# A change to a kernel

A Trainium2 kernel in raw Bass. Each change is traced through the code before it is run; then its result is given, and at the end why.

## The inputs

From the reference program:

~~~python
D_MODEL = 1024
BATCH = 1
SEQ = 256
DEPTH = 2
MOBA_HEADS = 8
HEAD_DIM = 64
MOBA_BLOCK = 256
MOBA_TOPK = 3
MOBA_Q_CHUNK = 16
MLA_HEADS = 8
MLA_Q_LORA = 384
MLA_KV_LORA = 256
MLA_NOPE = 64
MLA_ROPE = 32
MLA_V = 64
ROPE_THETA = 10000.0
DIFF_HEADS = 4
DIFF_QK = 64
DIFF_V = 2 * DIFF_QK
PLE_DIM = 256
Q_BLOCK = 128
NORM_EPS = 1e-5
NEG = -1e30
MOBA_W = MOBA_HEADS * HEAD_DIM
MLA_W = MLA_HEADS * MLA_V
DIFF_W = DIFF_HEADS * DIFF_V
DIFF_QK_W = DIFF_HEADS * 2 * DIFF_QK
IN_SIZES = (MOBA_W, MOBA_W, MOBA_W, MOBA_W,
            MLA_Q_LORA, MLA_KV_LORA, MLA_ROPE, MLA_W,
            DIFF_QK_W, DIFF_QK_W, DIFF_W, DIFF_W)
IN_WIDTH = sum(IN_SIZES)
N_BRANCH = 3
ALPHA = (2 * DEPTH) ** 0.25
BETA = (8 * DEPTH) ** -0.25
D_MIX = D_MODEL
GROUP_DIM = 64
W_A = D_MIX // 4
W_SSD = D_MIX // 2
W_CONF = D_MIX - W_A - W_SSD
A_CONV = 3
SSD_HEAD_DIM = 64
SSD_HEADS = W_SSD // SSD_HEAD_DIM
SSD_GROUPS = 2
SSD_STATE = 128
SSD_CONV = 4
SSD_CHUNK = 128
CONF_KERNEL = 31
def setup_inputs(seed=0):
    out = dict(first_inputs(seed))
    for name, value in second_inputs(seed + 1).items():
        if name != "x":
            out[name + "_2"] = value
    return out
def setup_inputs(seed=0):
    import zlib
    import numpy as np
    out = dict(_drawn_inputs(seed))
    spreads = {}
    factors = {'mla_q_norm_g': 8.0,
     'mla_kv_norm_g': 8.0,
     'diff_lambda': 2.862,
     'diff_subln_g': 8.0,
     'b_merge': 8.0,
     'conf_ln_g_2': 4.339,
     'conf_ln_b_2': 5.741,
     'norm_final_2': 8.107,
     'conv_ssd_b_2': 3.349,
     'ssd_norm_w_2': 3.432,
     'norm_ffn_2': 2.703}
    for name, (base, spread) in spreads.items():
        noise = np.random.default_rng([zlib.crc32(name.encode()), seed]).standard_normal(out[name].shape)
        drawn = base * np.exp(spread * noise) if base else spread * noise
        out[name] = __import__('jax').numpy.asarray(drawn.astype(out[name].dtype))
    for name, factor in factors.items():
        out[name] = (out[name] * factor).astype(out[name].dtype)
    return out
~~~

## The kernel

This version passes the check below. Parts that the changes do not touch are left out, as marked.

~~~python
from contextlib import ExitStack
import numpy as np
import concourse.bass as bass
from concourse import mybir
F32 = mybir.dt.float32
ACT = mybir.ActivationFunctionType
ALU = mybir.AluOpType
AX = mybir.AxisListType
P = 128
S = 256
TT = S // P
D = 1024
# ... lines 13 to 15 left out
HD = 64
# ... lines 17 to 22 left out
EXPERTS = 8
TOP = 2
# ... lines 25 to 35 left out
LOG_EXP = "natural_log_exp_and_others"
# ... lines 37 to 41 left out
C_IDENT, C_DIST, C_MASK, C_TRI, C_MASKT, C_ROT, C_COS, C_SIN, C_LAM, C_DESC, C_IOTA, C_END = (
# ... lines 43 to 86 left out
class Groups:
    def __init__(self, table, full, drained, banks=BANKS, own=None):
        self.names = [n for n, _ in table]
        self.owner = [o for _, o in table]
        self.bank = [(own or {}).get(n, i % banks) for i, n in enumerate(self.names)]
# ... lines 92 to 108 left out
        before = [i for i in range(g) if self.bank[i] == self.bank[g]]
# ... lines 110 to 171 left out
def build_kernel(nc, a, out):
    ctx = ExitStack()
    with ctx:
        def sb(name, shape, stack=ctx):
            return stack.enter_context(nc.sbuf_tensor(name, shape, F32))
        def sb_r(name, shape, stack=ctx):
            return stack.enter_context(nc.sbuf_tensor(name, shape, mybir.dt.float32r))
        def sem(name):
            return ctx.enter_context(nc.semaphore(name))
        def signal(name, per=0):
            return Signal(sem(name), per)
        bank = [ctx.enter_context(nc.psum_tensor(f"bank{i}", [P, 512], F32)) for i in range(8)]
# ... lines 184 to 189 left out
        cst = sb("cst", [P, C_END])
# ... lines 191 to 245 left out
        htokh = sb_r("h_tokens_high", [P, TT, D], m0)
# ... lines 247 to 268 left out
        chosen = sb("chosen", [P, TT, 8], m2)
        place = sb("place", [P, TT, 8], m2)
        place2 = sb("place2", [P, TT, 8], m2)
        router_w = sb("router_weights", [P, DT * 8], m2)
        over = sb("over", [P, 4, 8], m2)
        over_n = m2.enter_context(nc.sbuf_tensor("over_n", [P, 4], mybir.dt.int32))
# ... lines 275 to 299 left out
        pick = sb_r("pick", [P, 2, TT, S], m2)
# ... lines 301 to 413 left out
        OVER = TOP * S // (P + 1)
# ... lines 415 to 426 left out
        over_ready = signal("over_list_ready")
        def unit_used(eng, turn, m, s=0):
            eng.wait_ge(e_used.h, turn * UNITS_E + s * 6 + (m + 1))
        @block.sync
        def _(sp):
            sp.dma_start(cst[:, 0:P], a["cst"][:, 0:P]).then_inc(ident_in, 16)
            sp.dma_start(y[:, 0:DT, :].rearrange("p (t a) s -> p t (a s)", t=TT),
                         a["x"][0].rearrange("(t p) d -> p t d", p=P)).then_inc(x_in, 16)
            for layer in range(LAYERS):
                for u, (name, c0, cols, k) in enumerate(UNITS1[layer]):
# ... lines 437 to 440 left out
                    sp.dma_start(unit_view(u % RING, cols, k), dram.rearrange("(k p) n -> p k n", p=P)).then_inc(
                        landed[u % RING].h, 16)
                    if layer == 0 and u == RING - 1:
                        sp.dma_start(cst[:, P:], a["cst"][:, P:]).then_inc(cst_in, 16)
# ... lines 445 to 464 left out
            def expert(turn, e, ahead=None, done=0):
# ... lines 466 to 468 left out
                for j, (name, half) in enumerate(STEP_E):
# ... lines 470 to 485 left out
            for j, (name, half) in enumerate(STEP_E[2:]):
                load(0, 0, 6 + j, name, half, 0 if name == "moe_w_down_2" else 1)
            expert(0, 0, 1, done=1)
            with sp.Fori(1, EXPERTS - 1) as e:
                expert(e, e, e + 1)
            expert(EXPERTS - 1, EXPERTS - 1)
            sp.wait_ge(over_ready.h, 1)
            n_over = sp.value_load(over_n[0:1, 0:1], min_val=0, max_val=OVER)
            with sp.Fori(0, OVER) as k:
                with sp.If(n_over > k):
                    e = sp.value_load(over_n[0:1, bass.ds(k + 1, 1)], min_val=0, max_val=EXPERTS - 1)
                    for m in range(4):
                        load(k + EXPERTS, e, m, *FIRST_E[m], 0)
                    expert(k + EXPERTS, e)
# ... lines 500 to 525 left out
        PAIRS = EXPERTS // 2
# ... lines 527 to 530 left out
        rt_top, rt_exp, rt_mask, rt_place, htok_full, htok_ready, htokl_ready, x_done = (
# ... lines 532 to 542 left out
        def _(pe):
            owed = [None]
            def mm(dst, w, x, start, stop, share=False):
                ins = pe.matmul(dst, w, x, start=start, stop=stop, skip_group_check=share)
                if owed[0]:
                    ins.then_inc(owed[0].h, 1)
                    owed[0] = None
                return ins
            def split_project(b, slot, lo_at, x, count):
                wh, wl = (w[:, slot, :].rearrange("p (k n) -> p k n", n=S) for w in (whi, wlo))
                for t in range(2):
                    pe.wait_ge(lo_done.h, lo_at + t)
                    cols = slice(t * P, (t + 1) * P)
                    for kk in range(DT):
                        mm(views(b)[:, t, :], wh[:, kk, cols], x[0][:, kk, :], kk == 0, False)
                        mm(views(b)[:, t, :], wh[:, kk, cols], x[1][:, kk, :], False, False)
                        ins = mm(views(b)[:, t, :], wl[:, kk, cols], x[0][:, kk, :], False, kk == DT - 1)
                    ins.then_inc((used if t == 0 else count).h, 1)
            def split_project_first(b, slot, lo_at, x, count, wait_high, wait_low):
                wh, wl = (w[:, slot, :].rearrange("p (k n) -> p k n", n=S) for w in (whi, wlo))
                pe.wait_ge(lo_done.h, lo_at + 1)
                for kk in range(DT):
                    if kk % 2 == 0:
                        wait_high(kk // 2)
                    for t in range(2):
                        cols = slice(t * P, (t + 1) * P)
                        mm(views(b)[:, t, :], wh[:, kk, cols], x[0][:, kk, :], kk == 0 and t == 0, False, share=True)
                        mm(views(b)[:, t, :], wl[:, kk, cols], x[0][:, kk, :], False, False, share=True)
                for kk in range(DT):
                    if kk % 2 == 0:
                        wait_low(kk // 2)
                    for t in range(2):
                        ins = mm(views(b)[:, t, :], wh[:, kk, t * P:(t + 1) * P], x[1][:, kk, :], False,
                                 kk == DT - 1, share=True)
                        if kk == DT - 1:
                            ins.then_inc((used if t == 0 else count).h, 1)
            def split_half(b, half, slot, lo_at, x, count):
                wh, wl = (w[:, slot, :].rearrange("p (k n) -> p k n", n=512) for w in (whi, wlo))
                pe.wait_ge(lo_done.h, lo_at + half)
                for t in range(2):
                    cols = slice(half * S + t * P, half * S + (t + 1) * P)
                    for kk in range(4):
                        mm(views(b)[:, t, :], wh[:, kk, cols], x[0][:, kk, :], kk == 0, False)
                        mm(views(b)[:, t, :], wh[:, kk, cols], x[1][:, kk, :], False, False)
                        ins = mm(views(b)[:, t, :], wl[:, kk, cols], x[0][:, kk, :], False, kk == 3)
# ... lines 588 to 591 left out
            def split_values(b, slot, lo_at, x, count):
                wh, wl = (w[:, slot, :].rearrange("p (k n) -> p k n", n=S) for w in (whi, wlo))
                pe.wait_ge(lo_done.h, lo_at + 1)
                for t in range(TT):
                    rows = slice(t * P, (t + 1) * P)
# ... lines 597 to 601 left out
            def keep_busy(b, count):
                for _ in range(count):
                    pe.matmul(bank[b][:, :], zeros[:, 0:P], zeros[:, :], start=True, stop=True)
            pe.wait_ge(ones_set, 6)
            keep_busy(0, 22)
# ... lines 607 to 615 left out
            def layer_body(layer):
# ... lines 617 to 624 left out
                def take(cols, k):
# ... lines 626 to 628 left out
                    return unit_view(u % RING, cols, k)
# ... lines 630 to 649 left out
                def scores(n):
# ... lines 651 to 663 left out
                    def qk(m):
# ... lines 665 to 667 left out
                        part = slice(HD * (m % 2), HD * (m % 2) + HD)
                        return q[part, 2 * b + m // 2, :], q[part, 4 + 2 * b + m // 2, :]
# ... lines 670 to 708 left out
                for name, who in ORDER1:
# ... lines 710 to 752 left out
                    elif name[:1] == "r":
# ... lines 754 to 761 left out
                        mm(bank[b][0:MLA_D, 0:width], cst[0:MLA_D, C_ROT:C_ROT + MLA_D], src,
# ... lines 763 to 823 left out
            keep_busy(7, 10)
# ... lines 825 to 833 left out
            def take(cols, k):
                u = turn_to("plain")
                unit_wait(pe, first_units + u)
                return unit_view(u % RING, cols, k)
# ... lines 838 to 845 left out
            def route(j):
# ... lines 847 to 849 left out
                for kk in (2 * j, 2 * j + 1):
                    for t in range(TT):
                        ins = mm(bank[4][:, 8 * t:8 * t + 8], xT[:, kk, t * P:(t + 1) * P], wr_flat[:, kk, :],
                                 kk == 0 and t == 0, kk == DT - 1, share=True)
# ... lines 854 to 862 left out
            def mixer(m):
# ... lines 864 to 866 left out
                def project_out(j, tiles, last):
                    b = G2.index(f"wo{j}") % BANKS2
                    for n, kk in enumerate(tiles):
                        for t in range(2):
                            ins = mm(views(b)[:, t, :], outs[j][:, kk, t * P:(t + 1) * P], cat[:, kk, :],
                                     not last and n == 0 and t == 0, last and n == len(tiles) - 1, share=True)
# ... lines 873 to 887 left out
                def mean(name, src, tiles, t=0, width=D, wait_x=None):
                    b = G2.index(name) % BANKS2
                    for n, kk in enumerate(tiles):
# ... lines 891 to 894 left out
                for name, _ in ORDER2:
                    if name == "ms":
# ... lines 897 to 899 left out
                        keep_busy(7, 8)
# ... lines 901 to 908 left out
                    elif name == "acs":
# ... lines 910 to 912 left out
                        mm(bank[b][:, 0:8], cst[:, C_TRI:C_TRI + P], x[:, 0, :], True, True)
                        mm(bank[b][:, 8:16], cst[:, C_TRI + P:C_TRI + S], x[:, 0, :], True, False)
                        mm(bank[b][:, 8:16], cst[:, C_TRI:C_TRI + P], x[:, 1, :], False, True).then_inc(
                            full2.h, 1)
                    elif name[:3] == "acb":
# ... lines 918 to 921 left out
                        for t in range(2):
                            mm(views(b)[:, t, :], dtb[:, 0, 2 * j + t, :], cst[:, C_TRI:C_TRI + S], True, False)
                            ins = mm(views(b)[:, t, P:S], dtb[:, 1, 2 * j + t, :], cst[:, C_TRI:C_TRI + P],
# ... lines 925 to 994 left out
            def norm(n):
# ... lines 996 to 1002 left out
                if n < 3:
                    keep_busy(7, 4 if n == 1 else 14)
                if n > 1:
                    pe.wait_ge(nrm["h"].h, n - 1)
            def down(slot, lo_at, h_at, x):
                wh, wl = (w[:, slot, :].rearrange("p (k n) -> p k n", n=D) for w in (whi, wlo))
                for half in range(2):
# ... lines 1010 to 1012 left out
                    for t in range(half, DT, 2):
                        cols = slice(t * P, (t + 1) * P)
                        for kk in range(2):
                            mm(views(4 + t // 2)[:, half, :], wh[:, kk, cols], hfh[:, x, kk, :], False, False, share=True)
                            mm(views(4 + t // 2)[:, half, :], wh[:, kk, cols], hfl[:, x, kk, :], False, False, share=True)
                            ins = mm(views(4 + t // 2)[:, half, :], wl[:, kk, cols], hfh[:, x, kk, :], False, False,
                                     share=True)
# ... lines 1020 to 1042 left out
                    if u < 4:
                        split_project((u + 2) % 4, (q0 + u) % 2, lo_at, (hh, hl), ff_full)
                    else:
                        down((q0 + u) % 2, lo_at, jj * 2 + u, (u - 3) % 2)
            unit[0] += 6 * FF_LOOP
            splits[0] += 6 * FF_LOOP
            mixer(1)
# ... lines 1050 to 1076 stand in the diff
                pe.wait_ge(gates_in.h, gates_in.at(pair, half + 1))
                slots = slice(half * P, half * P + P)
                for t in range(TT):
                    pe.transpose(bank[5][:, t * P:(t + 1) * P], pick[:, buf, t, slots].bitcast(F32), ident)
                for t in range(TT):
                    ins = mm(bank[5][:, S:S + 2], pick[:, buf, t, slots].bitcast(F32), gsel[:, buf, t, :], t == 0,
                             t == TT - 1)
                ins.then_inc(put_full.h, 1)
            def combine(turn, js, banks):
                for j, b in zip(js, banks):
                    for t in range(2):
                        part = 2 * j + t
                        mm(views(b)[:, t, :], yeh[:, part * P:(part + 1) * P], put[:, :], True, False)
                        ins = mm(views(b)[:, t, :], yel[part // 4][:, (part % 4) * P:(part % 4 + 1) * P], put[:, :],
                                 False, True)
                    ins.then_inc(comb_full.h, 1)
            def x_of(side):
                buf, half = side
                slots = slice(half * P, half * P + P)
                return xgh[buf][:, :, slots], xgl[buf][:, :, slots]
# ... lines 1097 to 1109 left out
            def down_e(turn, m, half, s=0, first=False):
                wh, wl = (w[:, m % SPLITS_E, :].rearrange("p (k n) -> p k n", n=D) for w in (ewh, ewl))
                pe.wait_ge(eh_done.h, turn * UNITS_E + s * 6 + (m + 1))
                for kk in range(2):
                    for n in range(2):
                        cols = slice(n * 512, n * 512 + 512)
                        mm(bank[3 + n][:, :], hdTh[:, 2 * half + kk, :], wh[:, kk, cols], first and kk == 0, False,
                           share=True)
                        mm(bank[3 + n][:, :], hdTl[:, 2 * half + kk, :], wh[:, kk, cols], False, False, share=True)
                pe.wait_ge(el_done.h, turn * UNITS_E + s * 6 + (m + 1))
                for kk in range(2):
                    for n in range(2):
                        ins = mm(bank[3 + n][:, :], hdTh[:, 2 * half + kk, :], wl[:, kk, n * 512:n * 512 + 512],
                                 False, False, share=True)
# ... lines 1124 to 1192 left out
                    down_e(turn, 41, 0)
            def finish(turn):
                pe.wait_ge(comb.h, comb.at(turn, 0))
                pe.wait_ge(put_ready.h, put_ready.at(turn, 1))
                pe.wait_ge(ye_done.h, ye_done.at(turn, 1))
                combine(turn, (0, 1), (5, 6))
# ... lines 1199 to 1207 stand in the diff
            with pe.Fori(0, OVER) as k:
                with pe.If(n_over > k):
                    finish(k + (EXPERTS - 1))
                    pe.wait_ge(comb.h, comb.at(k + EXPERTS, 0))
                    first_step(k + EXPERTS, k + PAIRS, (0, 0))
                    expert(k + EXPERTS, k + PAIRS, (0, 0))
            finish(n_over + (EXPERTS - 1))
            for half in range(2):
                pe.wait_ge(comb.h, comb.at(n_over + (EXPERTS - 1), 2 * half + 2))
# ... lines 1217 to 1222 left out
        def _(act):
# ... lines 1224 to 1254 left out
            def drain(layer, name, dst, scale=1.0, rows=slice(0, P)):
# ... lines 1256 to 1272 left out
            def layer_body(layer):
# ... lines 1274 to 1281 left out
                def take_turned(n):
                    act.wait_ge(p_turned.h, p_turned.at(layer, n + 1))
                    maps = 2 if BATCHES[n][0] == "diff" else 4
                    for i, b in enumerate((4, 5, 6)):
# ... lines 1286 to 1300 left out
                def branch_high(n, c):
                    part = slice(4 * c, 4 * c + 4)
                    act.wait_ge(gated.h, gated.at(layer, n))
                    copy(yh[:, part, :], y[:, part, :]).then_inc(y_high.h, 1)
# ... lines 1305 to 1356 left out
                act.preload_act_table_set(LOG_EXP)
# ... lines 1358 to 1367 left out
                for j in range(4):
                    drain(layer, f"uq{j}", qb[0:MLA_D, 2 * j:2 * j + 2, :], MLA_D ** -0.5, slice(0, MLA_D))
                for j in range(4):
                    drain(layer, f"kn{j}", kb[0:HD, 2 * j:2 * j + 2, :], 1.0, slice(0, HD))
# ... lines 1372 to 1392 left out
                act.preload_act_table_set(LOG_EXP)
# ... lines 1394 to 1448 left out
                act.preload_act_table_set(LOG_EXP)
# ... lines 1450 to 1499 left out
            def high(turn, m, s=0):
                act.wait_ge(landed_e[slot_e(m)].h, turn * (16 * UNITS_E // RING_E) + s * 16 + 16 * (m // RING_E + 1))
                if not (isinstance(turn, int) and turn * UNITS_E + m < SPLITS_E):
# ... lines 1503 to 1508 left out
            def mixer(m):
# ... lines 1510 to 1515 left out
                act.preload_act_table_set(LOG_EXP)
# ... lines 1517 to 1581 left out
                act.preload_act_table_set(LOG_EXP)
                b = G2.wait_full(act, m, "gn")
                inv_std(rs2[:, 2:4, :], views(b), 0, d2a.h, drained2_at("gn")).then_inc(yz_std.h, 1)
                if m:
                    for u in range(3):
                        high(0, u)
                G2.wait_drained(act, m, "cm")
                fn(sq[:, 4:6, :], gc[:, :, :], ACT.Square).then_inc(cf_sq.h, 1)
                b = G2.wait_full(act, m, "cv")
# ... lines 1591 to 1596 stand in the diff
                        G2.wait_drained(act, n - 1, f"wo{j}")
                    square(j).then_inc(nrm["sq"].h, 1)
                act.preload_act_table_set(LOG_EXP)
                if n == 1:
                    high_ffn(0)
                act.wait_ge(nrm["full"].h, n)
                inv_std(rs2[:, 0, :], views(0)[:, 0, :], 0, nrm["log"].h, n).then_inc(nrm["std"].h, 1)
# ... lines 1604 to 1662 left out
            for half in range(2):
                for t in range(TT):
                    act.wait_ge(tok_std.h, t + 1)
                    fn(htokh[:, t, half * 512:half * 512 + 512], bank[2 * t + half][:, :], ACT.Identity,
                       scale=lsum[:, 3 * t:3 * t + 1]).then_inc(htok_ready.h, 1)
            def gathered(pair, part, buf, banks=(6, 7)):
                for n, b in enumerate(banks):
                    act.wait_ge(xg_full.h, xg_full.at(pair, 2 * part + n + 1))
                    for i in range(2):
                        k = 4 * part + 2 * n + i
                        ins = fn(xgh[buf][:, k, :], views(b)[:, i, :], ACT.Identity, scale=q2[:, Q_NF + k:Q_NF + k + 1])
# ... lines 1674 to 1726 left out
                    places(turn, half, before)
                    turned(turn, HS - 1)
            def gathered_first(pair):
                gathered(pair, 0, 0)
                gathered(pair, 1, 0, (4, 5))
            gathered_first(0)
# ... lines 1733 to 1741 stand in the diff
                with act.If(n_over > k):
                    result(k + (EXPERTS - 1), UNITS_E - 1)
                    for m in range(3):
                        high(k + EXPERTS, m)
                    gathered_first(k + PAIRS)
                    first_step(k + EXPERTS)
                    expert(k + EXPERTS, 0, last=True)
            result(n_over + (EXPERTS - 1), UNITS_E - 1)
            act.preload_act_table_set(LOG_EXP)
# ... lines 1751 to 1769 left out
        def _(dve):
            link_at = [0, 0]
            def tt_(dst, x, z, op):
                return nc.vector.tensor_tensor(dst, x, z, op)
            def ts(dst, x, s1, s2=None, op0=ALU.mult, op1=None):
                if op1 is None:
                    return nc.vector.tensor_scalar(dst, x, s1, None, op0)
                return nc.vector.tensor_scalar(dst, x, s1, s2, op0, op1)
            def stt(dst, x, s1, z, op0, op1):
                return nc.vector.scalar_tensor_tensor(out=dst, in0=x, scalar=s1, in1=z, op0=op0, op1=op1)
            turn = [0]
            def link(ins):
                link_at[0] += 1
                ins.then_inc(vlink.h, 1)
                dve.wait_ge(vlink.h, vlink.at(turn[0], link_at[0]))
            def layer_body(layer):
# ... lines 1786 to 1788 left out
                def softmax(n):
                    kind, bb = BATCHES[n]
                    dve.wait_ge(sc_full.h, sc_full.at(layer, n + 1))
                    dist = cst[:, C_DIST:C_DIST + S] if kind != "mla" else cst[:, C_MASK:C_MASK + S]
                    for m in range(4):
                        slope = {"moba": MOBA_SLOPES[(4 * bb + m) % 8], "mla": 1.0,
                                 "diff": DIFF_SLOPES[(2 * bb + m // 2) % 4]}[kind]
                        stt(sc[:, m, 0:S], dist, slope, bank[4 + m % 2][:, (m // 2) * S:(m // 2) * S + S],
                            ALU.mult, ALU.add)
                        ins = stt(sc[:, m, S:384], dist[:, P:S], slope,
                                  bank[6 + m % 2][:, (m // 2) * P:(m // 2) * P + P], ALU.mult, ALU.add)
                    link(ins)
                    nc.vector.tensor_reduce(nmax[:, 0:4], sc[:, :, 0:S], AX.X, ALU.max, negate=True)
                    nc.vector.tensor_reduce(nmax[:, 4:8], sc[:, :, S:384], AX.X, ALU.max, negate=True).then_inc(
# ... lines 1803 to 1805 left out
                    if kind == "diff":
                        second = pinv[:, :].rearrange("p (m c) -> p m c", c=2)[:, :, 1]
                        link(ts(second, second, lam[:, 2:3]))
# ... lines 1809 to 1816 left out
                def silu2(name, i, k):
                    b = G1.wait_full(dve, layer, name)
                    dve.wait_ge(z_tanh.h, z_tanh.at(layer, k + 1))
                    stt(zs[:, 2 * k:2 * k + 2, :], tmp[:, i, :].rearrange("p (t s) -> p t s", t=2), 1.0,
                        views(b), ALU.add, ALU.mult).then_inc(dr_v.h, 1)
                def gate(c):
                    stt(y[:, 4 * c:4 * c + 4, :], zs[:, 4 * c:4 * c + 4, :], 0.5, y[:, 4 * c:4 * c + 4, :],
                        ALU.mult, ALU.mult).then_inc(gated.h, 1)
                def branch_low(n, c):
                    part = slice(4 * c, 4 * c + 4)
                    dve.wait_ge(y_high.h, y_high.at(layer, n))
                    tt_(yl[:, part, :], y[:, part, :], yh[:, part, :].bitcast(F32), ALU.subtract).then_inc(y_split.h, 1)
                def pair_low(dst, b, high, ready, done, j):
                    pair = slice(2 * j, 2 * j + 2)
                    dve.wait_ge(ready.h, ready.at(layer, j + 1))
                    tt_(dst[:, pair, :], views(b), high[:, pair, :].bitcast(F32), ALU.subtract).then_inc(done.h, 1)
                def x_low(i):
                    dve.wait_ge(xh_ready.h, xh_ready.at(layer, i + 1))
                    pair = slice(2 * i, 2 * i + 2)
# ... lines 1836 to 1847 left out
                ts(par2[:, 0:24], par[:, P_BM:P_BM + 24], 0.5).then_inc(halfb.h, 1)
                ts(par2[:, 24:25], par[:, P_SUB:P_SUB + 1], par[:, P_LAM + 1:P_LAM + 2])
                lv = par[:, P_LQK:P1_END].rearrange("p (a b d) -> p a b d", b=2, d=HD)
                link(tt_(lam_p[:, :, :], lv[:, :, 0, :], lv[:, :, 1, :], ALU.mult))
                nc.vector.tensor_reduce(lam[:, 0:2], lam_p[:, :, :], AX.X, ALU.add).then_inc(lamp.h, 1)
# ... lines 1853 to 1860 left out
                for t in range(5):
                    ins = stt(cn[:, t, :], cq[:, t, :], par[:, P_GQ + t:P_GQ + t + 1], rstd[:, int(t >= 3), :],
# ... lines 1863 to 1866 left out
                def rope(name, dst, j):
                    b = G1.wait_full(dve, layer, name)
                    n = 1 if name == "rk" else 2
                    r = slice(HD, MLA_D)
                    def table(c):
                        return cst[r, c:c + S].unsqueeze(1).broadcast_to([ROPE, n, S])
# ... lines 1873 to 1896 left out
                link(stt(y[:, 8:12, :], y[:, 8:12, :], par2[:, 24:25], rstd[:, :, :], ALU.mult, ALU.mult))
# ... lines 1898 to 1902 left out
                for c, br in enumerate("abc"):
                    for j in range(4):
# ... lines 1905 to 1908 left out
                        if c == 0:
                            stt(dst, g, 1.0, views(b), ALU.add, ALU.mult).then_inc(dr_v.h, 1)
                            continue
                        u = tmp[:, j % 2, :].rearrange("p (t s) -> p t s", t=2)
                        stt(u, g, 1.0, views(b), ALU.add, ALU.mult).then_inc(dr_v.h, 1)
# ... lines 1914 to 1922 left out
                for j in range(4):
                    b = G1.wait_full(dve, layer, f"ou{j}")
                    stt(views(b), xT[:, 2 * j:2 * j + 2, :], 2 * ALPHA, views(b), ALU.mult, ALU.add).then_inc(
# ... lines 1926 to 1929 left out
                for j in range(4):
# ... lines 1931 to 1933 left out
                    stt(u, views(b), 1.0, pleT[:, 2 * j:2 * j + 2, :], ALU.add, ALU.mult).then_inc(dr_v.h, 1)
# ... lines 1935 to 1937 left out
                for j in range(4):
                    pair = slice(2 * j, 2 * j + 2)
# ... lines 1940 to 1942 left out
                for t in range(DT):
                    stt(r1[:, t, :], r1[:, t, :], par[:, P_LG + t:P_LG + t + 1], rstd[:, 0, :],
# ... lines 1945 to 1947 left out
            def low_part(k, n):
                dve.wait_ge(hh_ready.h, hh_ready.at(k, n + 1))
                pair = slice(2 * n, 2 * n + 2)
# ... lines 1951 to 1960 left out
            def mixer(m):
# ... lines 1962 to 1967 left out
                for c0, c1 in ((Q_CS, Q_DS), (Q_CC, Q_CCB), (Q_CG, Q_CB + 2)):
                    ins = ts(q2[:, c0:c1], q2[:, c0:c1], 0.5)
# ... lines 1970 to 1972 left out
                for t in range(DT):
                    ins = stt(h[:, t, :], xT[:, t, :], q2[:, Q_NM + t:Q_NM + t + 1], rs2[:, 0, :],
# ... lines 1975 to 1979 left out
                def conv(dsts, srcs, cols, bias, k0, k1):
                    for k in range(k0, k1):
                        for n, (dst, src, c, bb) in enumerate(zip(dsts, srcs, cols, bias)):
                            x = src[:, k:k + S]
                            if k == 0 and bb is not None:
                                ins = ts(dst, x, q2[:, c:c + 1], q2[:, bb:bb + 1], ALU.mult, ALU.add)
                            elif k == 0:
                                ins = ts(dst, x, q2[:, c:c + 1])
                            else:
                                dve.wait_ge(vlink.h, vlink.at(turn[0], link_at[0] - 1))
                                ins = stt(dst, x, q2[:, c + k:c + k + 1], dst, ALU.mult, ALU.add)
# ... lines 1991 to 2004 left out
                def step_sizes():
                    link(ts(dtt[:, 5, :], dtt[:, 3, :], 1.0, None, ALU.is_equal))
                    dve.wait_ge(dtl.h, dtl.at(m, 1))
                    tt_(dtt[:, 4, :], dtt[:, 4, :], dtt[:, 5, :], ALU.add)
                    link(stt(dtt[:, 3, :], dtt[:, 3, :], -1.0, dtt[:, 5, :], ALU.add, ALU.add))
# ... lines 2010 to 2012 left out
                    link(stt(dtt[:, 6, :], dtt[:, 0, :], 0.0, dtt[:, 4, :], ALU.max, ALU.add))
                    stt(dtt[:, 7, :].rearrange("p (t e) -> p t e", t=TT),
                        dtt[:, 6, :].rearrange("p (t e) -> p t e", t=TT), -1.0,
                        bc[:, 8:16].unsqueeze(1).broadcast_to([P, TT, 8]), ALU.mult, ALU.mult).then_inc(dta.h, 1)
                def gate_z(j):
                    b = drain(f"z{j}")
                    dve.wait_ge(z_t.h, z_t.at(m, j + 1))
                    stt(sz[:, 2 * j:2 * j + 2, :], ta[:, j], 1.0, views(b), ALU.add, ALU.mult).then_inc(d2v.h, 1)
                def masked(g):
                    b = drain(f"cb{g}")
                    tri = cst[:, C_TRI:C_TRI + S]
# ... lines 2024 to 2036 left out
                def state_out(j):
                    b = drain(f"ys{j}")
                    for t in range(2):
                        k = 2 * j + t
                        ins = stt(cat[:, 2 + k, :], xc[:, k, :], q2[:, Q_DS + k:Q_DS + k + 1], views(b)[:, t, :],
# ... lines 2042 to 2048 left out
                stt(gp[:, :, CONF_TAPS - 1:], ta[:, 0], 1.0, views(b), ALU.add, ALU.mult).then_inc(d2v.h, 1)
# ... lines 2050 to 2062 left out
                stt(dtt[:, 1, :], dtt[:, 0, :], -1.0, dtt[:, 0, :], ALU.mult, ALU.min).then_inc(dt_neg.h, 1)
# ... lines 2064 to 2066 left out
                ts(dtt[:, 3, :], dtt[:, 2, :], 1.0, None, ALU.add).then_inc(dt_w.h, 1)
# ... lines 2068 to 2104 left out
                stt(cat[:, 2:6, :], sz[:, :, :], 0.5, cat[:, 2:6, :], ALU.mult, ALU.mult).then_inc(yz_r.h, 1)
# ... lines 2106 to 2113 left out
                for t in range(4):
                    ins = stt(cat[:, 2 + t, :], cat[:, 2 + t, :], q2[:, Q_NW + t:Q_NW + t + 1], rs2[:, 2 + t // 2, :],
# ... lines 2116 to 2125 left out
                for t in range(2):
                    ins = stt(gc[:, t, :], gc[:, t, :], q2[:, Q_CG + t:Q_CG + t + 1], rs2[:, 1, :], ALU.mult, ALU.mult)
                link(ins)
                for t in range(2):
                    ins = ts(gc[:, t, :], gc[:, t, :], q2[:, Q_CB + t:Q_CB + t + 1], None, ALU.add)
                ins.then_inc(cf_half.h, 1)
                dve.wait_ge(cf_t.h, cf_t.at(m, 1))
                stt(cat[:, 6:8, :], tb[:, 0], 1.0, gc[:, :, :], ALU.add, ALU.mult).then_inc(cf_done.h, 1)
# ... lines 2134 to 2143 left out
            def silu_x(m, j):
                dve.wait_ge(xc_t.h, xc_t.at(m, j + 1))
                stt(xc[:, 2 * j:2 * j + 2, :], xth[:, 2 * j:2 * j + 2, :], 1.0, xc[:, 2 * j:2 * j + 2, :],
                    ALU.add, ALU.mult).then_inc(xc_done.h, 1)
            def norm(n, dst, w):
# ... lines 2149 to 2152 left out
                for t in range(DT):
                    ins = stt(dst[:, t, :], xT[:, t, :], q2[:, w + t:w + t + 1], rs2[:, 0, :], ALU.mult, ALU.mult)
# ... lines 2155 to 2168 left out
            def gate_up(step, half, b):
                dve.wait_ge(ff_t.h, step)
                stt(tb[:, half], ta[:, half], 1.0, views(b), ALU.add, ALU.mult).then_inc(ff_g.h, 1)
                dve.wait_ge(ff_g.h, step)
                dve.wait_ge(ff_full.h, step * 2)
                stt(hf[:, half], tb[:, half], 0.5, views(b + 1), ALU.mult, ALU.mult).then_inc(ff_raw.h, 1)
# ... lines 2175 to 2196 left out
            desc = cst[:, C_DESC:C_DESC + 8]
            tt_(below, desc.unsqueeze(1).broadcast_to([P, 8, 8]), desc.unsqueeze(2).broadcast_to([P, 8, 8]), ALU.is_gt)
# ... lines 2199 to 2203 left out
            tt_(pairs[0], other, own, ALU.is_gt)
            link(tt_(pairs[1], pairs[1], below.unsqueeze(1).broadcast_to([P, TT, 8, 8]), ALU.mult))
            link(tt_(pairs[0], pairs[0], pairs[1], ALU.add))
            link(nc.vector.tensor_reduce(lg[:, :, 2, :], pairs[0], AX.X, ALU.add))
            ts(chosen[:, :, :], lg[:, :, 2, :], 1.5, None, ALU.is_lt).then_inc(rt_mask.h, 1)
            dve.wait_ge(rt_mask.h, 1)
            link(ts(lg[:, :, 3, :], chosen[:, :, :], 1024.0, -1025.0, ALU.mult, ALU.add))
            def tokens_low(half):
                for t in range(TT):
                    dve.wait_ge(htok_ready.h, 2 * half + t + 1)
# ... lines 2214 to 2221 stand in the diff
                tt_(pick[:, buf, :, half * P:half * P + P], slots, where[:, :, bass.ds(e, 1)].broadcast_to([P, TT, P]),
                    ALU.is_equal).then_inc(picked.h, 1)
            def pick_gates(buf, half, e):
                nc.vector.tensor_copy(gsel[:, buf, :, half:half + 1], gmat[:, :, bass.ds(e, 1)]).then_inc(gates_in.h, 1)
            def silu_gate(turn, q):
                dve.wait_ge(mo_t.h, turn * HS + (q + 1))
                stt(tb[:, 0], ta[:, 0], 1.0, views(0), ALU.add, ALU.mult).then_inc(mo_g.h, 1)
# ... lines 2229 to 2235 left out
            def gathered_low(pair, part, buf, banks=(6, 7)):
                for n, b in enumerate(banks):
                    dve.wait_ge(xg_ready.h, xg_ready.at(pair, 2 * part + n + 1))
                    for i in range(2):
                        k = 4 * part + 2 * n + i
                        ins = stt(xgl[buf][:, k, :], views(b)[:, i, :], q2[:, Q_NF + k:Q_NF + k + 1],
                                  xgh[buf][:, k, :].bitcast(F32), ALU.mult, ALU.subtract)
                    ins.then_inc(xgl_ready.h, 1)
            def result_low(turn):
                for n in range(2):
                    dve.wait_ge(ye_high.h, ye_high.at(turn, n + 1))
                    stt(yel[n][:, :], bank[3 + n][:, :], gcol[:, 0:1], yeh[:, n * 512:n * 512 + 512].bitcast(F32),
# ... lines 2248 to 2268 left out
            def expert(turn, before=None, last=False, ahead=None):
# ... lines 2270 to 2279 left out
                if ahead is not None:
                    for half in range(2):
                        pick_slots(ahead % 2, half, place, 2 * ahead + half)
# ... lines 2283 to 2285 left out
                if before is not None:
                    add_result(before, 3, 5)
                low(turn, 12)
                if ahead is not None:
                    gathered_low(ahead, 0, ahead % 2)
                    for half in range(2):
# ... lines 2292 to 2297 stand in the diff
                    turned_low(turn, HS - 2)
                    low(turn, 37)
                    silu_gate(turn, HS - 1)
                    low(turn, 38)
                    low(turn, 39)
                    low(turn, 40)
# ... lines 2304 to 2316 stand in the diff
            link(ts(lg[:, :, 1, :], lg[:, :, 2, :], 0.5, None, ALU.is_lt))
            link(tt_(lg[:, :, 3, :], chosen[:, :, :], lg[:, :, 1, :], ALU.subtract))
            nc.vector.tensor_reduce(lg[:, :, 4, 0:1], lg[:, :, 0, :], AX.X, ALU.max)
            link(tt_(lg[:, :, 2, :], lg[:, :, 3, :], lg[:, :, 0, :], ALU.mult))
            link(nc.vector.tensor_reduce(lg[:, :, 4, 1:2], lg[:, :, 2, :], AX.X, ALU.add))
            link(tt_(lg[:, :, 5, 0:1], lg[:, :, 4, 1:2], lg[:, :, 4, 0:1], ALU.subtract))
            tt_(lg[:, :, 5, 0:1], lg[:, :, 5, 0:1],
                lsum[:, 0:6].rearrange("p (t c) -> p t c", t=TT)[:, :, 0:1], ALU.mult).then_inc(rt_top.h, 1)
            dve.wait_ge(rt_exp.h, 1)
            link(ts(lg[:, :, 7, 2:3], lg[:, :, 6, 0:1], 1.0, None, ALU.add))
            link(nc.vector.reciprocal(lg[:, :, 7, 0:1], lg[:, :, 7, 2:3]))
            link(tt_(lg[:, :, 7, 1:2], lg[:, :, 6, 0:1], lg[:, :, 7, 0:1], ALU.mult))
            tt_(lg[:, :, 1, :], lg[:, :, 1, :], spread(lg[:, :, 7, 0:1]), ALU.mult)
            link(tt_(lg[:, :, 3, :], lg[:, :, 3, :], spread(lg[:, :, 7, 1:2]), ALU.mult))
            link(tt_(gmat[:, :, :], lg[:, :, 1, :], lg[:, :, 3, :], ALU.add))
# ... lines 2332 to 2349 stand in the diff
                    result_low(k + (EXPERTS - 1))
                    finish(k + (EXPERTS - 1))
                    e = dve.value_load(over_n[0:1, bass.ds(k + 1, 1)], min_val=0, max_val=EXPERTS - 1)
                    turn2 = k + EXPERTS
                    for half in range(2):
                        pick_slots(0, half, place2, e)
                        pick_gates(0, half, e)
# ... lines 2357 to 2362 left out
            result_low(n_over + (EXPERTS - 1))
            finish(n_over + (EXPERTS - 1))
            dve.wait_ge(last_in.h, 16 * 7)
            for t in range(TT):
                dve.wait_ge(last_std.h, t + 1)
                for half in range(2):
                    n = 2 * t + half
                    stt(h[:, 2 * n:2 * n + 2, :].rearrange("p a s -> p (a s)"), bank[1 + 2 * half + t][:, :], lsum[:, 3 * t:3 * t + 1],
# ... lines 2371 to 2440 left out
def kernel(**inputs):
# ... lines 2442 to 2447 left out
    given["cst"] = table
# ... lines 2449 to 2467 left out
~~~

## The check

Each version is built for the chip and then run in the instruction-level simulator with its race detector on. The run must end, and the outputs must be finite and agree with the reference within bounds. A version can fail by a data race, a semaphore race, a deadlock, NaN or inf, wrong values, a read of memory that it has not written, or a refusal by the build. The simulator fills memory that was never written with NaN and refuses most reads of bytes that still belong to an earlier tile. The race detector takes semaphore waits and drains, with what follows from them, as order. Queue order serves between TensorE's matmuls and transposes, except in the row-tile case below; on another engine it does not order a compute instruction's write after an earlier compute instruction's read, whatever the distance. It also counts as data races, when nothing orders them, two engines on one PSUM bank and 32-partition quadrant, reads included; two matmuls from different row tiles of one tiling mode into one bank and quadrant; and two Pool instructions in which different Q7 cores both read or both write the same 16 partitions, the cores being counted from each operand's start partition. A wait on an engine's compute instruction covers its earlier compute instructions. Most reads of SBUF or PSUM bytes last written under another tensor's name are refused, padding included.

## Change 1, to the kernel above

~~~diff
--- before.py
+++ after.py
@@ -1050,27 +1050,32 @@
             assert unit[0] == len(units2)
             route(3)
             turn_tokens(3)
-            keep_busy(7, 4)
+            keep_busy(7, 6)
             pe.wait_ge(rt_mask.h, 1)
             tri, all_ = cst[:, C_TRI:C_TRI + P], cst[:, C_TRI + P:C_TRI + S]
             mm(bank[5][:, 0:8], tri, chosen[:, 0, :], True, True)
             mm(bank[5][:, 8:16], all_, chosen[:, 0, :], True, False)
             mm(bank[5][:, 8:16], tri, chosen[:, 1, :], False, True).then_inc(rt_place.h, 1)
-            mm(bank[5][:, 16:24], all_, chosen[:, 0, :], True, False)
-            mm(bank[5][:, 16:24], all_, chosen[:, 1, :], False, True).then_inc(rt_place.h, 1)
-            keep_busy(7, 6)
+            mm(bank[4][:, 16:24], all_, chosen[:, 0, :], True, False)
+            mm(bank[4][:, 16:24], all_, chosen[:, 1, :], False, True).then_inc(rt_place.h, 1)
+            keep_busy(7, 4)
             def gather(pair, part, buf, banks=(6, 7)):
                 if part == 0:
                     pe.wait_ge(picked.h, picked.at(pair, 2))
+                pe.wait_ge(htok_ready.h, 2 * part + 2)
+                for n, b in enumerate(banks):
+                    for kk in range(2):
+                        cols = slice((4 * part + 2 * n + kk) * P, (4 * part + 2 * n + kk + 1) * P)
+                        for t in range(TT):
+                            mm(bank[b][:, kk * S:(kk + 1) * S], htokh[:, t, cols], pick[:, buf, t, :],
+                               kk == 0 and t == 0, False, share=True)
                 pe.wait_ge(htokl_ready.h, 2 * part + 2)
                 for n, b in enumerate(banks):
                     for kk in range(2):
-                        k = 4 * part + 2 * n + kk
+                        cols = slice((4 * part + 2 * n + kk) * P, (4 * part + 2 * n + kk + 1) * P)
                         for t in range(TT):
-                            cols = slice(k * P, (k + 1) * P)
-                            mm(bank[b][:, kk * S:(kk + 1) * S], htokh[:, t, cols], pick[:, buf, t, :], t == 0, False)
                             ins = mm(bank[b][:, kk * S:(kk + 1) * S], htokl[:, t, cols], pick[:, buf, t, :], False,
-                                     t == TT - 1)
+                                     t == TT - 1, share=True)
                     ins.then_inc(xg_full.h, 1)
             def turn_places(turn, pair, buf, half):
                 pe.wait_ge(picked.h, picked.at(pair, half + 1))
@@ -1199,9 +1204,10 @@
                 pe.wait_ge(ye_done.h, ye_done.at(turn, 2))
                 combine(turn, (2, 3), (7, 0))
             first_step(0, 0, (0, 0))
-            pe.wait_ge(over_ready.h, 1)
-            n_over = pe.value_load(over_n[0:1, 0:1], min_val=0, max_val=OVER)
             for e in range(EXPERTS):
+                if e == EXPERTS - 1:
+                    pe.wait_ge(over_ready.h, 1)
+                    n_over = pe.value_load(over_n[0:1, 0:1], min_val=0, max_val=OVER)
                 at = [((n // 2) % 2, n % 2) for n in (e, e + 1)]
                 expert(e, e // 2, at[0], e - 1 if e else None, at[1] if e + 1 < EXPERTS else None,
                        e // 2 + 1 if e % 2 and e + 1 < EXPERTS else None)
@@ -1591,6 +1597,8 @@
                 inv_std(rs2[:, 1, :], views(b)[:, 0, :], 0, d2a.h, drained2_at("cv")).then_inc(cf_std.h, 1)
                 act.wait_ge(cf_half.h, cf_half.at(m, 1))
                 fn(tb[:, 0], gc[:, :, :], ACT.Tanh).then_inc(cf_t.h, 1)
+                if m:
+                    act.preload_act_table_set(LOG_EXP)
             def norm(n):
                 for j in range(4):
                     if n < 3:
@@ -1733,9 +1741,10 @@
             act.wait_ge(rt_top.h, 1)
             fn(lg[:, :, 6, 0:1], lg[:, :, 5, 0:1], ACT.Exp).then_inc(rt_exp.h, 1)
             first_step(0)
-            act.wait_ge(over_ready.h, 1)
-            n_over = act.value_load(over_n[0:1, 0:1], min_val=0, max_val=OVER)
             for e in range(EXPERTS):
+                if e == EXPERTS - 1:
+                    act.wait_ge(over_ready.h, 1)
+                    n_over = act.value_load(over_n[0:1, 0:1], min_val=0, max_val=OVER)
                 expert(e, e % 2, e - 1 if e else None, e + 1 == EXPERTS,
                        e // 2 + 1 if e % 2 and e + 1 < EXPERTS else None)
             with act.Fori(0, OVER) as k:
@@ -2214,8 +2223,7 @@
                     part = slice(half * 512, half * 512 + 512)
                     stt(htokl[:, t, part], bank[2 * t + half][:, :], lsum[:, 3 * t:3 * t + 1],
                         htokh[:, t, part].bitcast(F32), ALU.mult, ALU.subtract).then_inc(htokl_ready.h, 1)
-            tokens_low(0)
-            dve.wait_ge(rt_place.h, 2)
+            dve.wait_ge(rt_place.h, 1)
             link(tt_(place[:, :, :], bank[5][:, 0:16].rearrange("p (t e) -> p t e", t=TT), lg[:, :, 3, :], ALU.add))
             slots = cst[:, C_IOTA:C_IOTA + P].unsqueeze(1).broadcast_to([P, TT, P])
             def pick_slots(buf, half, where, e):
@@ -2292,6 +2300,8 @@
                         pick_gates(ahead % 2, half, 2 * ahead + half)
                     middle_step(turn, 0)
                     gathered_low(ahead, 1, ahead % 2)
+                if isinstance(turn, int) and turn == 0:
+                    overfull()
                 with dve.Fori(0 if ahead is None else 1, HS - 3 if last else HS - 1) as s:
                     middle_step(turn, s)
                 if last:
@@ -2304,13 +2314,24 @@
                     times_up(turn, HS - 1, 38)
                     low(turn, 41)
                     turned_low(turn, HS - 1)
+            def overfull():
+                ts(place2[:, :, :], place[:, :, :], -float(P), None, ALU.add)
+                link(nc.vector.tensor_reduce(over[:, 2, 0:1], over[:, 0, :], AX.X, ALU.add))
+                link(tt_(over[:, 0, :], over[:, 0, :], cst[:, C_DESC:C_DESC + 8], ALU.mult))
+                for k in range(OVER):
+                    link(nc.vector.tensor_reduce(over[:, 1, 0:1], over[:, 0, :], AX.X, ALU.max))
+                    link(ts(over[:, 2, k + 1:k + 2], over[:, 1, 0:1], -1.0, float(EXPERTS), ALU.mult, ALU.add))
+                    link(stt(over[:, 0, :], over[:, 0, :], over[:, 1, 0:1], over[:, 0, :], ALU.is_lt, ALU.mult))
+                ts(over_n[:, :], over[:, 2, 0:4], float(EXPERTS - 1), None, ALU.min).then_inc(over_ready.h, 1)
             def finish(turn):
                 dve.wait_ge(comb.h, comb.at(turn, 0))
                 for j, b in enumerate((5, 6, 7, 0)):
                     add_result(turn, j, b)
             for half in range(2):
                 pick_slots(0, half, place, half)
-            ts(over[:, 0, :], bank[5][:, 16:24], P + 0.5, None, ALU.is_gt)
+            tokens_low(0)
+            dve.wait_ge(rt_place.h, 2)
+            ts(over[:, 0, :], bank[4][:, 16:24], P + 0.5, None, ALU.is_gt)
             tokens_low(1)
             gathered_low(0, 0, 0)
             gathered_low(0, 1, 0, (4, 5))
@@ -2332,18 +2353,11 @@
             link(ts(gmat[:, :, :], gmat[:, :, :], 0.5))
             for half in range(2):
                 pick_gates(0, half, half)
-            ts(place2[:, :, :], place[:, :, :], -float(P), None, ALU.add)
-            link(nc.vector.tensor_reduce(over[:, 2, 0:1], over[:, 0, :], AX.X, ALU.add))
-            link(tt_(over[:, 0, :], over[:, 0, :], cst[:, C_DESC:C_DESC + 8], ALU.mult))
-            for k in range(OVER):
-                link(nc.vector.tensor_reduce(over[:, 1, 0:1], over[:, 0, :], AX.X, ALU.max))
-                link(ts(over[:, 2, k + 1:k + 2], over[:, 1, 0:1], -1.0, float(EXPERTS), ALU.mult, ALU.add))
-                link(stt(over[:, 0, :], over[:, 0, :], over[:, 1, 0:1], over[:, 0, :], ALU.is_lt, ALU.mult))
-            ts(over_n[:, :], over[:, 2, 0:4], float(EXPERTS - 1), None, ALU.min).then_inc(over_ready.h, 1)
             first_step(0)
-            dve.wait_ge(over_ready.h, 1)
-            n_over = dve.value_load(over_n[0:1, 0:1], min_val=0, max_val=OVER)
             for e in range(EXPERTS):
+                if e == EXPERTS - 1:
+                    dve.wait_ge(over_ready.h, 1)
+                    n_over = dve.value_load(over_n[0:1, 0:1], min_val=0, max_val=OVER)
                 expert(e, e - 1 if e else None, e + 1 == EXPERTS, e // 2 + 1 if e % 2 and e + 1 < EXPERTS else None)
             with dve.Fori(0, OVER) as k:
                 with dve.If(n_over > k):
~~~

### Trace

1. The hunks in order.
   - PE, routing: the `keep_busy(7, …)` counts change from 4 and 6 to 6 and 4. The per-expert totals move from `bank[5][:, 16:24]` to `bank[4][:, 16:24]`.
   - PE, `gather`: split into a high pass gated by `htok_ready` and a low pass gated by `htokl_ready`, with `share=True` and one start per bank.
   - PE, ACT and DVE: the `over_ready` wait and the load of `n_over` move to `e == EXPERTS - 1`.
   - ACT, `mixer(1)`: an extra table preload.
   - DVE: `tokens_low(0)` moves after the two `pick_slots`. The wait before `place` drops to `rt_place` 1; a wait for 2 precedes `over`, which now reads bank 4.
   - DVE: the overflow block becomes `overfull()`, called in turn 0 of `expert`.

2. Do the `keep_busy` changes disturb anything? They are TensorE writes to bank 7 from `zeros`, and the later gather into bank 7 is on the same queue. The totals stay at 10. This closes.

3. Does `place` read finished data with `rt_place` at 1? The increment sits on `mm(bank[5][:, 8:16], tri, chosen[:, 1, :], False, True)`, the third matmul. MATMULs complete in program order, by the Trainium skill's tensor engine page, so columns 0:16 are complete. The totals now go to bank 4, so PE does not write bank 5 during this read. Next, a second `rt_place` increment after the bank 4 pair brings it to 2. Both increments come from PE in order, so the thresholds are unambiguous.

4. Does the write to bank 4 destroy router logits? `route` put them at columns 0:16, and `start=True` clears the written bits of the bank, not the data. PE has waited for `rt_mask`, whose value comes from `chosen`, built from those logits through `lg`. The printed later code uses `lg`. The lines holding the logits' drain are left out, but `chosen` cannot exist before them. No printed reader of the logits follows.

5. Is the new accumulation in `gather` right? For one bank:
   - kk=0, t=0 starts and clears the bank;
   - kk=0, t=1 adds to columns 0:256;
   - kk=1, t=0 has no start, finds clear bits at 256:512 and overwrites;
   - kk=1, t=1 adds;
   - the low pass adds with no start.

   Each bank has a single start, so the zero-region rule in the Trainium skill's PSUM page is kept. The slice `(4 * part + 2 * n + kk) * P` equals the old `k * P`: part 0 covers 0 to 3 and part 1 covers 4 to 7. The values close.

6. Are the high operands ready? `htok_ready` counts 2 after half 0 (t=0,1) and 4 after half 1. Part 0 reads column tiles 0–3, the 512 columns of half 0. Part 1 reads tiles 4–7, half 1. `pick` is covered by `picked.at(pair, 2)`. The operands close.

7. Which reads did the old `htokl_ready` wait protect, and are they still protected? The old part 1 waited for `htokl_ready` 4 before its first write. The fourth increment is in `tokens_low(1)`, and DVE's `ts(over[:, 0, :], bank[5][:, 16:24], …)` stood before that call. The wait therefore covered the read of the totals, as a wait on a compute instruction covers that engine's earlier compute instructions.

   The new DVE order is `pick_slots` twice (`picked` 2), `tokens_low(0)` (`htokl_ready` 2), wait `rt_place` 2, the read of `bank[4][:, 16:24]`, then `tokens_low(1)` (`htokl_ready` 4).

   The first gather's part 1 uses banks (4, 5): ACT's `gathered(pair, 1, 0, (4, 5))` and DVE's `gathered_low(0, 1, 0, (4, 5))` show it. Its first write is n=0, b=4, kk=0, t=0 with start, into columns 0:256 of all partitions. That includes 16:24, the bytes that `over` reads.

8. What has PE waited on by then? Part 0 gives `picked` 2, `htok_ready` 2 and `htokl_ready` 2. Part 1 gives `htok_ready` 4 before the high pass; `htokl_ready` 4 comes only after the bank 4 and bank 5 high matmuls. The `picked` and `htokl_ready` 2 increments belong to DVE instructions before the `over` read, so they do not cover it.

   Does `htok_ready` 4 cover it through ACT? ACT's loop waits `tok_std.h, t + 1` and scales `bank[2 * t + half]`, then moves to half 1 with the same thresholds. No wait in that loop concerns `over`. The read therefore has no printed order against the high write.

9. Could the timing or an omitted line give order? After `htokl_ready` reaches 2, PE still runs the low pass of part 0, eight matmuls, so the read may happen first in time. That is not a wait, and between PE and DVE the detector takes only semaphore waits and drains, with what follows from them, as order. The body of PE's `first_step` is left out; an extra wait between the two parts cannot be excluded, but nothing printed suggests one, and the old `htokl_ready` wait alone supplied this order. If the overwrite did come first, `over` would also compare token sums with 128.5.

10. Is bank 5 hurt by the earlier start of part 1? Its only printed reader there is the `place` computation. It is linked and precedes `pick_slots`, so `picked` 2 covers it. Bank 5 closes.

11. Banks 6 and 7 in part 0 of the first gather: `tokens_low` reads banks 0, 2, 1 and 3 only, so dropping the initial `htokl_ready` wait exposes nothing printed there. Some earlier readers of 6 and 7 are in omitted lines.

12. Does delaying `over_ready` deadlock? It is raised in DVE's turn 0, before any engine's wait ahead of turn 7. SP waits for it only after its own expert loop. Turn 0 itself needs neither `n_over` nor `over_n`. `n_over` is loaded before its first use in the overflow loops. This closes.

13. Are the operands of `overfull` ordered? `over[:, 0, :]` is written long before, and many `link` waits on later DVE instructions follow it. `place` is linked. Inside the function each dependent step is linked; `place2` is covered by the following link before its use in the overflow turns. The function is defined before the call is made. Nothing fails here.

14. The added preload follows the mixer's Tanh. The Trainium skill describes a table load as copying a set of functions into the active tables; no data buffer is touched.

15. Weighing: accumulation, counts and the relocated overflow block hold. The riskiest access is the part 1 high write to bank 4, released by `htok_ready` 4 while DVE's read of bank 4 columns 16:24 follows its last covered increment. It is both an overlap in bytes and a bank-and-quadrant conflict with no ordering wait in print. The forecast is a data race, with the unseen `first_step` body as the remaining doubt.

Verdict before the run: it fails with a data race (chance of passing: 20 in 100).

### Result

The version failed with a data race.

~~~text
PsumBankConflict: PSUM bank conflict (core 0): PE WRITE(bank4) and the earlier DVE READ(bank4) both use PSUM bank 4, partitions 0-31, and nothing orders them: the earlier instruction is DVE instruction #801 and engine PE is only synchronized with DVE instructions through #800.
Prior Instruction I-16272 : DVE TensorScalarPtr wait:S[places_full]>=2 out=[dt.float32@over_set:[[32, 128], [1, 8]]] in=[dt.float32@bank4_set+16:[[512, 128], [1, 8]], 128.5] op0=AluOpType.is_gt reverse0=False op1=AluOpType.bypass reverse1=False apply_transpose=False is_tensor_scalar_addr=False is_scalar_tensor_tensor=False is_tensor_tensor_scan=False negate_second_output=False 
Current Instruction I-8739 :  PE Matmult wait:S[h_tokens_high]>=4 out=[dt.float32@bank4_set:[[512, 128], [1, 256]]] in=[dt.float32r@pick_set:[[1024, 128], [1, 256]], dt.float32r@h_tokens_high_set+512:[[2048, 128], [1, 128]]] start_tensor_calc=True stop_tensor_calc=False tile_size=(128, 128) tile_position=(0, 0) 
~~~

## Trying a fix

Steps 7 to 9 found this fault. DVE #801 is the `over` read of bank 4; #800 ends `tokens_low(0)`, giving `htokl_ready` 2. PE's write waits `h_tokens_high` 4, which cannot cover #801. Reading before `tokens_low(0)` puts the read under PE's existing wait.

~~~diff
--- before.py
+++ after.py
@@ -2330,7 +2330,7 @@
             for half in range(2):
                 pick_slots(0, half, place, half)
-            tokens_low(0)
             dve.wait_ge(rt_place.h, 2)
             ts(over[:, 0, :], bank[4][:, 16:24], P + 0.5, None, ALU.is_gt)
+            tokens_low(0)
             tokens_low(1)
             gathered_low(0, 0, 0)
~~~

PE's part 0 low pass waits for `htokl_ready` 2, and those increments now follow the `over` read, so part 1's write to bank 4 is ordered after it. No semaphore count changes. The totals' matmuls need nothing from `tokens_low(0)`, so the earlier `rt_place` wait makes no cycle. The write of `over` moves before the first `htok_ready` wait; an earlier user of its bytes is the small remaining doubt, along with a fault hidden later. Chance of passing: 86 in 100.

The patched version passed the check.

The run bears out that the `over` read, placed before `tokens_low(0)`, is ordered before PE's write; the patched version was not run on a chip. The patch cures the fault with the waits already there, and the split gather stays. `tokens_low(0)` now stands behind the `rt_place` 2 wait and the read. The doubt about an earlier user of the bytes of `over` did not show. That PE runs part 0 before part 1 rests on the left-out body of its `first_step`; the message agrees, since it has PE synchronized with DVE through #800.

## Why change 1 failed

The deciding rules are the check's: two engines on one PSUM bank and 32-partition quadrant need order, and a wait on an engine's compute instruction covers it and that engine's earlier compute instructions. Before the change, part 1's `htokl_ready` 4 wait, ahead of any write, protected the read, which was then of bank 5.

The Trainium skill's PSUM page says the chip does not arbitrate: an overlap raises `PSUM_COLLISION` and spoils reads. On a chip the read can go wrong if the two meet or if the write lands first (not run).

The trace in hindsight. The forecast was right, and by the true cause. Steps 7 and 8 decided it.

Step 9 left open a wait hidden in PE's `first_step`; the result settles that none ordered this pair. Step 4 rested in part on the omitted drain of the logits, and step 11 on omitted earlier users of banks 6 and 7; the patched version passed with both unchanged.

To carry over. When a matmul pass is moved ahead of a wait, list every earlier access, read or write, by another engine to the PSUM bank and quadrants it writes that the wait also covered, and check that a remaining wait, directly or through a third engine, reaches a compute instruction or an explicit drain of that engine at or after that access.
